# A change to a kernel

A Trainium2 kernel in raw Bass. Each change is traced through the code before it is run; then its result is given, and at the end why.

## The inputs

From the reference program:

~~~python
D_MODEL = 1024
BATCH = 1
SEQ = 512
DEPTH = 1
DEC_BATCH = 8
DEC_SEQ = 4
PAST_LEN = 4096
PAGE_SIZE = 128
N_META = 16
D_CONV = D_MODEL // 2
CONV_W = 31
N_HEADS = 8
HEAD_DIM = 64
D_ATTN = N_HEADS * HEAD_DIM
IDX_HEADS = 8
IDX_DIM = 64
TOP_K_MAX = 256
N_BUCKETS = 32
MAX_EXACT = N_BUCKETS // 2
REL_MAX_DIST = 128
D_FF = 2816
FFN_CONV_W = 3
Q_BLOCK = 64
EPS = 1e-6
ATTN_SCALE = HEAD_DIM ** -0.5
IDX_SCALE = (IDX_HEADS * IDX_DIM) ** -0.5
N_IN = 2 * D_CONV + 3 * D_ATTN + IDX_HEADS * IDX_DIM + IDX_DIM + IDX_HEADS + 2 * D_MODEL
kernel_name = 'hybrid_conformer_dsa_convffn_step'
_drawn_inputs = setup_inputs
def setup_inputs(seed: int = 0) -> dict:
    key = jax.random.key(seed)
    ks = jax.random.split(key, 32)
    n_pages = PAST_LEN // PAGE_SIZE
    n_used = DEC_BATCH * n_pages
    n_pool = n_used + n_used // 4
    def nrm(k, shape, s):
        return jax.random.normal(k, shape, jnp.float32) * s
    return {
        'x_prompt': nrm(ks[0], (BATCH, SEQ, D_MODEL), 1.0),
        'x_sample': nrm(ks[1], (DEC_BATCH, DEC_SEQ, D_MODEL), 1.0),
        'cache_k': nrm(ks[2], (DEPTH, n_pool, PAGE_SIZE, N_HEADS, HEAD_DIM), 1.0),
        'cache_v': nrm(ks[3], (DEPTH, n_pool, PAGE_SIZE, N_HEADS, HEAD_DIM), 1.0),
        'cache_idx_k': nrm(ks[4], (DEPTH, n_pool, PAGE_SIZE, IDX_DIM), 1.0),
        'page_table': jax.random.permutation(ks[5], n_pool)[:n_used].reshape(DEC_BATCH, n_pages).astype(jnp.int32),
        'state_conv': nrm(ks[6], (DEPTH, DEC_BATCH, CONV_W - 1, D_CONV), 0.5),
        'state_ffn_conv': nrm(ks[7], (DEPTH, DEC_BATCH, FFN_CONV_W - 1, D_FF), 1.0),
        'meta_tokens': nrm(ks[8], (N_META, D_MODEL), 1.0),
        'g_attn_norm': 1.0 + nrm(ks[9], (DEPTH, D_MODEL), 0.02),
        'w_in': nrm(ks[10], (DEPTH, D_MODEL, N_IN), D_MODEL ** -0.5),
        'conv_w': nrm(ks[11], (DEPTH, CONV_W, D_CONV), CONV_W ** -0.5),
        'conv_b': nrm(ks[12], (DEPTH, D_CONV), 0.02),
        'conv_ln_g': 1.0 + nrm(ks[13], (DEPTH, D_CONV), 0.02),
        'conv_ln_b': nrm(ks[14], (DEPTH, D_CONV), 0.02),
        'w_a_out': nrm(ks[15], (DEPTH, D_CONV, D_MODEL), D_CONV ** -0.5),
        'q_norm_g': 1.0 + nrm(ks[16], (DEPTH, HEAD_DIM), 0.02),
        'k_norm_g': 1.0 + nrm(ks[17], (DEPTH, HEAD_DIM), 0.02),
        'rel_bias': nrm(ks[18], (N_BUCKETS, N_HEADS), 0.5),
        'w_b_out': nrm(ks[19], (DEPTH, D_ATTN, D_MODEL), D_ATTN ** -0.5),
        'w_o': nrm(ks[20], (DEPTH, D_MODEL, D_MODEL), D_MODEL ** -0.5),
        'g_ffn_norm': 1.0 + nrm(ks[21], (DEPTH, D_MODEL), 0.02),
        'w_up': nrm(ks[22], (DEPTH, D_MODEL, 2 * D_FF), D_MODEL ** -0.5),
        'ffn_conv_w': nrm(ks[23], (DEPTH, FFN_CONV_W, D_FF), FFN_CONV_W ** -0.5),
        'ffn_conv_b': nrm(ks[24], (DEPTH, D_FF), 0.02),
        'w_down': nrm(ks[25], (DEPTH, D_FF, D_MODEL), D_FF ** -0.5),
    }
def setup_inputs(seed=0):
    import zlib
    import numpy as np
    out = dict(_drawn_inputs(seed))
    spreads = {}
    factors = {'conv_b': 4.132,
     'conv_ln_g': 6.946,
     'conv_ln_b': 8.0,
     'q_norm_g': 8.0,
     'k_norm_g': 8.15,
     'g_ffn_norm': 2.707,
     'ffn_conv_b': 5.733,
     'rel_bias': 3.137}
    for name, (base, spread) in spreads.items():
        noise = np.random.default_rng([zlib.crc32(name.encode()), seed]).standard_normal(out[name].shape)
        drawn = base * np.exp(spread * noise) if base else spread * noise
        out[name] = __import__('jax').numpy.asarray(drawn.astype(out[name].dtype))
    for name, factor in factors.items():
        out[name] = (out[name] * factor).astype(out[name].dtype)
    return out
~~~

## The kernel

This version passes the check below. Parts that the changes do not touch are left out, as marked.

~~~python
from contextlib import ExitStack
import numpy as np
import concourse.bass as bass
from concourse import mybir
# ... lines 5 to 10 stand in the diff
ACT = mybir.ActivationFunctionType
AX = mybir.AxisListType
D_MODEL, SEQ, DEC_BATCH, DEC_SEQ = 1024, 512, 8, 4
PAST_LEN, PAGE_SIZE, N_META = 4096, 128, 16
D_CONV, CONV_W, N_HEADS, HEAD_DIM = 512, 31, 8, 64
IDX_DIM, TOP_K, N_BUCKETS, REL_MAX_DIST = 64, 256, 32, 128
D_FF, FFN_CONV_W, EPS = 2816, 3, 1e-6
ATTN_SCALE = HEAD_DIM ** -0.5
IDX_SCALE = (N_HEADS * IDX_DIM) ** -0.5
NS = DEC_BATCH * DEC_SEQ
NPR = SEQ + N_META
T = NS + NPR
HALF = T // 2
P = 128
NT = -(-T // P)
ROWS = [min(P, T - P * r) for r in range(NT)]
KM = D_MODEL // P
KC = D_CONV // P
# ... lines 29 to 31 left out
BIG = 1e30
NPAGE = PAST_LEN // PAGE_SIZE
SUB = P // NPAGE
JT = PAST_LEN // P
SEGS = 4
REACH = 480
TOEP = REACH + P
# ... lines 39 to 48 left out
def _pack_layout():
    at = 0
# ... lines 51 to 62 left out
def shape_constants():
# ... lines 64 to 99 left out
    toep = np.zeros((N_BUCKETS + 1, TOEP + P - 1), np.float32)
# ... lines 101 to 107 left out
    return pack, toep, new
# ... lines 109 to 126 left out
def build_in(nc, IN, OUT, ctx):
    def sem(name):
        return ctx.enter_context(nc.semaphore(name))
    def scratch(name, shape, dt=F32):
        return nc.dram_tensor(name, shape, dt, kind="Internal").ap()
    top = [16512]
    def region(nbytes):
        at = top[0]
        top[0] += -(-nbytes // 32) * 32
        assert top[0] <= 229368, top[0]
        return at
    class Place:
# ... lines 139 to 145 stand in the diff
            return t
    fixed = Place(region(16128), 16128)
    XN = region(KM * T * 4)
    WR = region(2 * 16384)
    LONG = region(17920 + 10240 + 11232 + 33600)
    QKT, VN, IDX, ATT = LONG, LONG + 17920, LONG + 28160, LONG + 39392
    M1 = region(KM * T * 4)
    SGB = region(KM * T * 4)
    SEL = region(4 * T * 4)
# ... lines 155 to 157 left out
    g64 = fixed("g64", [P, 2, HEAD_DIM])
# ... lines 159 to 173 left out
    ident, ones = C("ident"), C("ones")
    conv_col = cols[:, 0:KC * 34].rearrange("p (c k) -> p c k", k=34)
# ... lines 176 to 181 left out
    qT, kT = q("qT", [P, KC, T]), q("kT", [P, KC, T])
    vnat = Place(VN, 10240)("vnat", [P, NT, 512])
# ... lines 184 to 188 left out
    q = Place(ATT, 33600)
    xnat = q("xnat", [P, NT, D_MODEL])
    xjunk = q("xjunk", [P, D_MODEL])
    q = Place(M1, 2 * KM * T * 4)
    rows_conv, rows_ffn, rows_norm = q("rows_conv", [34, D_CONV]), q("rows_ffn", [4, D_FF]), q("rows_norm", [2, D_MODEL])
    toep_hot, toep_row = q("toep_hot", [N_BUCKETS + 1, TOEP + P - 1]), q("toep_row", [N_HEADS, TOEP + P - 1])
    q = Place(ATT, 33600)
    kraw = q("kraw", [P, JT * IDX_DIM])
    kselT = [q(f"kselT{i}", [P, JT // 2, P]) for i in range(2)]
    prod = q("prod", [P, JT, NS])
    qis = q("qis", [P, DEC_BATCH, 2, NS])
    wB = q("wB", [P, DEC_BATCH, N_HEADS * DEC_SEQ])
    q = Place(ATT, 33600)
    gluT = q("gluT", [P, KC, GLU_T])
    hT = q("hT", [P, KC, T])
# ... lines 204 to 206 left out
    q = Place(ATT, 33600)
    toep = q("toep", [P, N_HEADS, TOEP])
    pr = [q(f"pr{i}", [P, T]) for i in range(2)]
    pT = q("pT", [P, NT, P])
    hotk = [q("hotk0", [N_BUCKETS, DEC_SEQ, TOP_K + NS])]
    psnew = q("psnew", [NS, P])
    q = Place(M1, KM * T * 4)
    m1 = q("m1", [P, KM, T])
    sgb = Place(SGB, KM * T * 4)("sgb", [P, KM, T])
    x2T = Place(SGB, KM * T * 4)("x2T", [P, KM, T])
    q = Place(M1, 2 * KM * T * 4)
    q = Place(SGB, KM * T * 4)
# ... lines 219 to 224 stand in the diff
    tapped = [nc.alloc_sbuf_tensor_at(f"tapped{i}", [P, T], F32, offset=at) for i, at in enumerate((SA + 8448 + CONV_W * P * 4, IDX + (NT - 1) * T * 4))]
    HOT = P // 2
    q = Place(IDX, 11232)
    hot_a, hot_b = [q("hot_a0", [P, HOT, 16], F16)], [q("hot_b0", [P, HOT, 48], F16)]
    q = Place(SA, 26700)
    hot_a.append(q("hot_a1", [P, HOT, 16], F16))
    hot_b.append(q("hot_b1", [P, HOT, 48], F16))
    q = Place(SA, 26700)
    segS = q("segS", [P, 1024 + NS])
    junk = q("junk", [P, 1024 + NS])
    qdup = nc.alloc_sbuf_tensor_at("qdup", [NS, N_HEADS, 2, IDX_DIM], F32, offset=q.at)
# ... lines 236 to 239 left out
    q = Place(SA, 26700)
# ... lines 241 to 243 left out
    q = Place(XN, KM * T * 4)
# ... lines 245 to 250 left out
    q = Place(WR + 16384, 16384)
    tokB = [q(f"tokB{i}", [N_BUCKETS, 4 * TOP_K]) for i in range(2)]
    hotk.append(q("hotk1", [N_BUCKETS, DEC_SEQ, TOP_K + NS]))
    hi_at, lo_at = Place(XN, KM * T * 4), Place(M1, KM * T * 4)
    xnH, xnL = hi_at("xnH", [P, KM, T], F32R), lo_at("xnL", [P, KM, T], F32R)
    wraw, wlo, whi = [], [], []
    for i in range(3):
        at = LONG + 16384 * i
# ... lines 259 to 261 left out
    q = Place(SEL, 4 * T * 4 + 26700)
    atail = q("atail", [P, NF, 18])
    fst = q("fst", [P, NF, 16])
    ychunk = [nc.alloc_sbuf_tensor_at(f"ychunk{i}", [P, NT, P], F32, offset=q.at + NT * P * 4 * i) for i in range(2)]
# ... lines 266 to 270 left out
    spots += [q.at + tile * i for i in range((q.end - q.at) // tile)]
# ... lines 272 to 284 left out
    oT = qT
    def st(a, n=1):
        return stat[:, a:a + n]
    ws = stat[:, 0:NT * 8].rearrange("p (r h) -> p r h", h=8)
    ssq, rms = st(40, 8), st(48, 8)
    rm2, rm3 = st(56, 8), st(64, 8)
    offj = st(72, JT)
    thr_need = st(104, 2 * NS)
# ... lines 293 to 299 stand in the diff
    G = [nc.alloc_psum_tensor(f"G{i}", [P, 2, 512], F32) for i in range(2)]
    TB = nc.alloc_psum_tensor("TB", [P, 2, 512], F32)
    UB = nc.alloc_psum_tensor("UB", [P, 2, 512], F32)
    w_in = IN["w_in"][0].rearrange("(k p) n -> p k n", p=P)
    w_up = IN["w_up"][0].rearrange("(k p) n -> p k n", p=P)
    w_dn = IN["w_down"][0].rearrange("(k p) n -> p k n", p=P)
# ... lines 306 to 311 left out
    blocks.append(("ya", KC, D_MODEL, [(0, D_MODEL, IN["w_a_out"][0].rearrange("(k p) n -> p k n", p=P))]))
    blocks.append(("yb", KC, D_MODEL, [(0, D_MODEL, IN["w_b_out"][0].rearrange("(k p) n -> p k n", p=P))]))
# ... lines 314 to 321 left out
    def fview(buf, i):
        k, n, _ = fblocks[i]
# ... lines 324 to 328 left out
    products += [(k, c) for c in range(KC) for k in ("a", "g")]
    products += [("ga", n) for n in range(4, KM)] + [("cv", c) for c in range(2)] + [(k, n) for k in ("gb", "ya") for n in range(KM)]
    products += [("at", a) for a in range(NT * N_HEADS)]
# ... lines 332 to 341 left out
    for key in products:
        if key[0] not in ("at", "cv", "ua", "ub", "dn"):
# ... lines 344 to 349 left out
    g_ready, g_freed = sem("g_ready"), [sem("g_freed0"), sem("g_freed1")]
    s_pack, s_rows, s_misc = sem("s_pack"), sem("s_rows"), sem("s_misc")
    s_x = [sem(f"s_x{r}") for r in range(NT)]
    s_out = sem("s_out")
    s_y = [sem("s_y0"), sem("s_y1")]
    names = """cols_ready cols_done toep_ready toep_done toep_scr toep_loaded x_sq x_scaled x_trans xn_done qk_nat
# ... lines 356 to 364 stand in the diff
        hot_page dve_tap pool_tap pool_product diag_w_ready diag_used qis_clear""".split()
    S = {n: sem(n) for n in names}
    k_stored = [sem("k_stored0"), sem("k_stored1")]
    s_kraw = sem("s_kraw")
    s_tok = [sem("s_tok0"), sem("s_tok1")]
    s_qb = [sem(f"s_qb{i}") for i in range(4)]
# ... lines 371 to 375 left out
    scr_toep = scratch("scr_toep", [N_HEADS, TOEP + P - 1])
# ... lines 377 to 387 left out
    def tiles(r):
        return P * r, ROWS[r]
    def att_tile(r):
        t0, n = tiles(r)
        first = max(t0, NS)
        return first, t0 + n - first, t0 + n - NS, REACH - (first - NS)
# ... lines 394 to 403 left out
    def freed(eng, key):
        eng.wait_ge(g_freed[turn[key] % 2], turn[key] // 2 + 1)
    def bank(key):
        return G[turn[key] % 2], (g_freed[turn[key] % 2], turn[key] // 2 + 1)
# ... lines 408 to 413 left out
    COMPARE = 32
# ... lines 415 to 431 left out
    def out_rows(eng, prompt, decode, src, done, which):
        for r in which:
# ... lines 434 to 437 left out
            else:
                a = P * r - NS
                eng.dma_start(prompt[a:a + ROWS[r]], x[0:ROWS[r]]).then_inc(done, 16)
# ... lines 441 to 453 left out
    def _(sp):
        sp.dma_start(pack[:, :], IN["c_pack"]).then_inc(s_pack, 16)
        for dst, src in ((rows_norm[0:1, :], IN["g_attn_norm"]), (rows_norm[1:2, :], IN["g_ffn_norm"]),
# ... lines 457 to 460 left out
            sp.dma_start(dst, src).then_inc(s_rows, 16)
        for i in range(SUB):
            sp.dma_start(page_i[i::SUB, :], IN["page_table"].rearrange("b n -> n b"), allow_slow_non_contiguous=True).then_inc(s_misc, 16)
        for i, name in enumerate(("q_norm_g", "k_norm_g")):
            sp.dma_start(g64[:, i, :], bass.AP(IN[name].tensor, 0, [[0, P], [1, HEAD_DIM]])).then_inc(s_misc, 16)
        def lists(b):
            sp.wait_ge(S["list_ready"], 2 * (b + 1))
            sp.dma_start(scr_row[b].rearrange("(q a c) -> a q c", q=4, a=16), row_list[:, :, :]).then_inc(S["list_stored"], 16)
            sp.dma_start(scr_tok[b].rearrange("(q a c) -> a q c", q=4, a=16), tok_list[:, :, :]).then_inc(S["list_stored"], 16)
            sp.wait_ge(S["list_stored"], 32 * (b + 1))
            sp.dma_start(gather_row[:, b, :], scr_row[b].rearrange("(x p) -> p x", p=P), allow_slow_non_contiguous=True).then_inc(S["list_loaded"], 16)
        for i, (name, k, n, parts) in enumerate(blocks):
# ... lines 473 to 475 left out
            if name == "yb":
                conv_done(sp)
                sp.wait_ge(S["prompt_mask"], NT - 1)
                sp.wait_ge(S["nat_trans"], 3 * NT)
                for buf in range(2):
                    sp.wait_ge(k_stored[buf], 16 * (4 - 2 * buf))
                sp.wait_ge(s_out, 16 * 2 * (NT + 1))
                sp.wait_ge(S["q_stored"], 16)
                for t in range(NS):
                    if t >= 4:
                        sp.wait_ge(S["qk_done"], t - 3)
                    sp.dma_start(qB[:, t % 4, :], bass.AP(scr_q.tensor, t * 512, [[0, P], [1, 512]])).then_inc(s_qb[t % 4], 16)
# ... lines 488 to 494 stand in the diff
                ready(sp, ("yb", 0))
                sp.dma_start(fstn[:, :], IN["state_ffn_conv"][0].rearrange("b e c -> (b e) c")).then_inc(S["fst_loaded"], 16)
            if i >= 2:
                sp.wait_ge(g_ready, last_use[blocks[i - 2][0]] + 1)
            for a, b, src in parts:
                sp.dma_start(ring(i, k, n)[:, :, a:b], src).then_inc(w_loaded[i % 2], 16)
        ready(sp, ("yb", KM - 1))
        for i, (k, n, parts) in enumerate(fblocks):
            if 3 <= i < NF + 3:
                ready(sp, ("ub", i - 3))
            elif i >= NF + 3 and (i - 3 - NF) % 2:
                ready(sp, ("dn", (i - 3 - NF) // 2))
            elif i >= NF + 3:
                sp.wait_ge(S["dn_half"], (i - 3 - NF) // 2 + 1)
            for a, b, src in parts:
                sp.dma_start(fview(wraw, i)[:, :, a:b], src).then_inc(f_loaded[i % 3], 16)
    @block.tensor
    def _(pe):
        def begin(key):
# ... lines 514 to 516 left out
            if key[0] not in ("at", "cv", "ua", "ub", "dn"):
                at = block_at[block_of(key)]
                pe.wait_ge(w_loaded[at % 2], loads_at[at])
# ... lines 520 to 522 left out
        def natural(key, n):
            r = key[1]
            t0, rows = tiles(r)
# ... lines 526 to 594 left out
        for r in range(NT):
# ... lines 596 to 598 left out
            pe.transpose(TB[:, 1, 0:rows], kinat[0:rows, r, 0:2 * IDX_DIM], ident[0:rows, 0:rows]).then_inc(S["t1_ready"], 1)
# ... lines 600 to 633 left out
        for h in range(N_HEADS):
            lo = 64 * (h % 2)
# ... lines 636 to 646 left out
        for i in range(4 * N_HEADS):
            r, h = 1 + i // N_HEADS, i % N_HEADS
            t0, rows, seen, _ = att_tile(r)
            if i >= 2:
                pe.wait_ge(S["pi_relu"], i - 1)
            buf, lo = (TB, UB)[i % 2], 64 * (h % 2)
# ... lines 653 to 704 left out
        for i in range(2 * KC):
            if i >= 1:
                pe.wait_ge(S["st_done"], i)
            pe.transpose(TB[:, 0, 0:120], stn[:, i // KC, (i % KC) * P:(i % KC + 1) * P], ident[0:120, 0:120]).then_inc(S["st_ready"], 1)
        taps_done = [0]
        def conv_taps(count):
            for _ in range(count):
# ... lines 712 to 715 left out
                half, at = divmod(k, TAPS_A)
# ... lines 717 to 730 left out
        pe.wait_ge(S["st_done"], 2 * KC)
# ... lines 732 to 743 left out
        pe.wait_ge(S["st_done"], 2 * KC)
        freed(pe, ("a", KC - 1))
        for i, (a, b, _) in enumerate(CONV_ROWS):
            if i >= 1:
                pe.wait_ge(S["cvo_done"], i)
            for c in range(KC):
                last = pe.transpose(TB[0:b - a, 0, c * P:(c + 1) * P], gluT[:, c, a:b], ident)
            last.then_inc(S["cvo_ready"], 1)
        for n in range(4):
            transposed(("gb", n), KM, 512, (n % 4) * P, xnT)
        for stage in range(2):
            if stage == 0:
                conv_done(pe)
            else:
                pe.wait_ge(S["ln_sq"], KC)
            for i, (a, b) in enumerate(halves()):
                for c in range(KC):
                    src = hT[:, c, a:b] if stage == 0 else gluT[:, c, a:b]
                    last = pe.matmul(UB[:, i, 0:b - a], ones, src, start=(c == 0), stop=(c == KC - 1))
            last.then_inc(S["ln_mm"], 1)
            for n in range(4 + 2 * stage, 6 + 2 * stage):
                transposed(("gb", n), KM, 512, (n % 4) * P, xnT)
        pe.wait_ge(S["silu_done"], KC)
        for n in range(KM):
            transposed(("ya", n), KC, D_MODEL, n * P, hT)
        def logits(a):
# ... lines 770 to 790 stand in the diff
                                    ident[0:rows, 0:rows])
            last.then_inc(S["at_trans"], 1)
        def weighted_sum(a):
# ... lines 794 to 813 stand in the diff
            if bb == 0 and g:
                pe.wait_ge(S["pv_masked"], g)
            for qq in range(DEC_SEQ):
                i = DEC_SEQ * bb + qq
                last = pe.matmul(UB[:, 1, 0:TOP_K + NS], relpad[:, 120 - 8 * i:248 - 8 * i], hotk[b % 2][:, qq, :],
                                 start=(i == 0), stop=(i == 15))
            last.then_inc(S["hotk_used"], 1)
        def group_logits(g):
            rows = slice(g * P, (g + 1) * P)
            pe.wait_ge(S["qk_done"], 16 * (g + 1))
            if g:
                pe.wait_ge(S["ov_done"], g)
            for c in range(2):
                pe.transpose(TB[:, 1, c * P:(c + 1) * P], lgat[:, g, c, :], ident)
            pe.transpose(TB[:, 1, 256:288], lnew[:, rows], ident[0:NS, 0:NS])
            pe.matmul(TB[:, 1, 300:301], C("spread", NS)[:, rows], nold[0:NS], start=True, stop=True)
            pe.matmul(TB[:, 1, 304:336], C("spread", NS)[:, rows], newneg[:, :], start=True, stop=True).then_inc(S["grp_lt"], 1)
        def group_probs(g):
            pe.wait_ge(S["grp_prob"], g + 1)
            for c in range(2):
                pe.transpose(TB[:, 1, c * P:(c + 1) * P], lts[:, c * P:(c + 1) * P], ident)
            pe.transpose(TB[0:NS, 1, 256:384], lts[:, 256:288], ident).then_inc(S["grp_pt"], 1)
        def values_sum(i):
            g, il = i // 16, i % 16
            if il == 0:
                pe.wait_ge(S["grp_ptd"], g + 1)
                pe.matmul(UB[:, 1, :], psnew[:, :], vnat[0:NS, 0, :], start=True, stop=False, skip_group_check=True).then_inc(S["new_used"], 1)
            buf, arrived, count = value_buffer(i)
            pe.wait_ge(arrived, count)
            at = 32 * (il // 4)
            for c in range(2):
                last = pe.matmul(UB[at:at + 32, 1, :], psT[:, c, il, :], buf[:, c, :], start=False, stop=(il == 15 and c == 1), skip_group_check=True)
            last.then_inc(S["pv_used"], 1)
        def group_out(g):
            pe.wait_ge(S["pv_masked"], g + 1)
            for c in range(KC):
                last = pe.matmul(TB[:, 1, c * 16:(c + 1) * 16], ovm[:, c * P:(c + 1) * P], C("token_of"), start=True, stop=True)
            last.then_inc(S["ov_ready"], 1)
        pe.wait_ge(S["newhot_loaded"], 32)
        pe.wait_ge(S["relpad_done"], 2)
        logits(0)
        logits(1)
        for a in range(NT * N_HEADS):
            turn_probs(a)
# ... lines 858 to 863 stand in the diff
                group_logits(AT_LOGITS[a])
            if a in AT_PROBS:
                group_probs(AT_PROBS[a])
            if a in AT_VALUES:
# ... lines 868 to 879 stand in the diff
        pe.wait_ge(S["xres_loaded"], 16 * X_PIECES)
        def square_sum(n):
            pe.wait_ge(S["x2_sq"], n + 1)
            for i, (a, b) in enumerate(halves()):
                last = pe.matmul(UB[:, i, 0:b - a], ones, sq560[:, a:b], start=(n == 0), stop=(n == KM - 1))
            last.then_inc(S["x2_mm"], 1)
        for n in range(KM):
            out, w = begin(("wo", n)), weights(("wo", n), KM, 512)
            for i, (a, b) in enumerate(halves()):
                for k in range(KM):
                    last = pe.matmul(out[:, i, 0:b - a], w[:, k, (n % 4) * P:(n % 4 + 1) * P], m1[:, k, a:b], start=(k == 0), stop=(k == KM - 1))
                    for r in range(NT if k == 0 else 0):
                        t0, rows = tiles(r)
                        c, d = max(t0, a), min(t0 + rows, b)
                        if c < d:
                            pe.matmul(out[:, i, c - a:d - a], xres[0:rows, r, n * P:(n + 1) * P], ident[0:rows, c - t0:d - t0],
# ... lines 896 to 901 left out
        for f in range(NF):
            last = pe.transpose(TB[:, f // 11, (f % 11) * 16:(f % 11 + 1) * 16], fstn[:, f * P:(f + 1) * P], ident[0:16, 0:16])
# ... lines 904 to 927 left out
        def out_trans(n):
# ... lines 929 to 931 left out
            for r in range(NT):
                t0, rows = tiles(r)
# ... lines 934 to 954 left out
    def _(dve):
        step = InOrder(dve, S["dv_own"])
# ... lines 957 to 966 left out
        def xn_out(r):
            t0, rows = tiles(r)
# ... lines 969 to 1018 left out
        for i in range(4 * N_HEADS):
            r, h = 1 + i // N_HEADS, i % N_HEADS
            _, rows, seen, u0 = att_tile(r)
# ... lines 1022 to 1026 left out
        def search_step():
# ... lines 1028 to 1039 left out
            for r in range(1, NT):
                _, rows, seen, _ = att_tile(r)
                at = r - 1 if i == COMPARE else r + 3
# ... lines 1043 to 1061 left out
        for s, key in enumerate(SLOTS):
            kind, r = key
            if kind in "qk":
                t0, rows = tiles(r)
# ... lines 1066 to 1069 left out
                step(dve.tensor_reduce(ssq[0:rows, 0:8], natsq[0:rows, :].rearrange("p (h d) -> p h d", d=64), AX.X, ALU.add), S["kin_done"])
                step(dve.tensor_scalar(v, ssq[0:rows, 0:8], 1.0 / HEAD_DIM, EPS, ALU.mult, ALU.add))
# ... lines 1072 to 1078 left out
                step(dve.tensor_tensor(dst, src[0:rows, 0, :].rearrange("p (h d) -> p h d", d=64), y.unsqueeze(2).to_broadcast([rows, 8, 64]), ALU.mult), free)
                gain = g64[0:rows, "qk".index(kind), :].unsqueeze(1).to_broadcast([rows, 8, 64])
                step(dve.tensor_tensor(dst, dst, gain, ALU.mult), S["qk_nat"])
            if kind == "g":
                src, free = bank(("a", r))
                freed(dve, key)
                a3 = src[:, :, 0:HALF]
                decode = gluT[:, r, GLU:].rearrange("p (b e) -> p b e", b=DEC_BATCH)[:, :, EXT:]
                if r == 0:
                    for c in range(KC):
# ... lines 1089 to 1093 left out
            for _ in range(bis_after[key]):
                search_step()
        for r in range(1, NT):
            _, rows, seen, _ = att_tile(r)
            sc, thr = sel[0:rows, r - 1, NS:NS + seen], bitsP[0:rows, r - 1:r].bitcast(F32)
            at_thr, rank = junk[0:rows, 0:seen], compared[0:rows, r - 1, 0:seen]
            step(dve.tensor_scalar(at_thr, sc, thr, None, ALU.is_equal))
# ... lines 1101 to 1107 stand in the diff
        step(dve.tensor_copy(thr_need[0:NS, 2:4], TB[0:NS, 1, 32:34]))
        step(dve.tensor_copy(natS[0:NS, :], thr_need[0:NS, 2:4]))
        thr32, need32 = natS[0:NS, 0:1], natS[0:NS, 1:2]
        step(dve.tensor_scalar(diag[:, 0:NS], ident[0:NS, 0:NS], thr32, None, ALU.mult))
        step(dve.tensor_scalar(diag[:, NS:], ident[0:NS, 0:NS], need32, None, ALU.mult), S["diag_ready"])
        new_in, at32, cum32, m32 = newsc[:, :], newm[:, 0:NS], newm[:, NS:2 * NS], newm[:, 2 * NS:]
# ... lines 1114 to 1117 left out
        def spread_j(x):
            return x.unsqueeze(2).to_broadcast([P, NS, JT])
        def v3(x):
            return x[:, :].rearrange("p (t j) -> p t j", j=JT)
        def prefix(src, dst, which):
            step(dve.tensor_tensor_scan(dst[:, :], src[:, :], src[:, :], 0.0, ALU.add, ALU.max))
            step(dve.tensor_tensor(scan_base, v3(dst)[:, :, 0], v3(src)[:, :, 0], ALU.subtract))
            step(dve.tensor_tensor(scan_tot, v3(dst)[:, :, JT - 1], scan_base, ALU.subtract), S["rank_ready"])
            dve.wait_ge(S["rank_mm"], which)
            step(dve.tensor_tensor(scan_base, TB[:, 1, 128:128 + NS], scan_base, ALU.subtract))
# ... lines 1128 to 1131 left out
        step(dve.tensor_copy(eqtot[0:NS], TB[0:NS, 1, 192:193]))
# ... lines 1133 to 1135 left out
        step(dve.tensor_scalar(cum32, cum32, eqtot[0:NS], need32, ALU.add, ALU.is_le))
# ... lines 1137 to 1147 left out
        for x in range(2 * DEC_BATCH):
# ... lines 1149 to 1152 left out
            one, other = hot_a[i], hot_b[i]
            step(dve.tensor_tensor(one[:, :, :], tai[:, part].unsqueeze(2).to_broadcast([P, HOT, 16]), iota, ALU.is_equal), free=True)
            step(dve.tensor_tensor(other[:, :, 0:16], tci[:, part].unsqueeze(2).to_broadcast([P, HOT, 16]), iota, ALU.is_equal))
            for qq in range(2):
                keys = slice(qq * JT, (qq + 1) * JT)
                step(dve.tensor_tensor(other[:, keys, 32:48], other[:, keys, 0:16], offj.unsqueeze(2).to_broadcast([P, JT, 16]), ALU.mult),
# ... lines 1159 to 1162 left out
        dve.wait_ge(S["st_done"], 2 * KC)
# ... lines 1164 to 1177 left out
        dve.wait_ge(S["ln_mm"], 1)
        for c in range(KC):
            step(dve.scalar_tensor_tensor(halved(hT[:, c, :]), UB[:, :, 0:HALF], -1.0 / D_CONV, halved(hT[:, c, :]), ALU.mult, ALU.add), S["ln_ready"])
        dve.wait_ge(S["ln_mm"], 2)
        step(dve.tensor_scalar(halved(lnt[:, 0, :]), UB[:, :, 0:HALF], 1.0 / D_CONV, EPS, ALU.mult, ALU.add))
        rsqrt(lnt[:, 1, :], lnt[:, 0, :], lnt[:, 2, :])
# ... lines 1184 to 1203 stand in the diff
            dve.wait_ge(s_qb[i % 4], 16 * (i // 4 + 1))
            x = ksel[i % 4]
            step(dve.tensor_tensor(x[:, :, :], x[:, :, :], qB[:, qq, :].unsqueeze(1).to_broadcast([P, 2, 512]), ALU.mult))
            col = (i % 16) * 8
            for c in range(2):
                last = dve.tensor_reduce(lgat[:, g, c, col:col + 8], x[:, c, :].rearrange("p (h d) -> p h d", d=64), AX.X, ALU.add)
# ... lines 1210 to 1212 left out
        for n in range(KM):
            src, free = bank(("ya", n))
            ready(dve, ("ya", n))
            freed(dve, ("ga", n))
# ... lines 1217 to 1219 left out
        def hot_buckets(b):
            dve.wait_ge(s_tok[b % 2], 16 * (b // 2 + 1))
            if b >= 2:
                dve.wait_ge(S["hotk_used"], b - 1)
# ... lines 1224 to 1228 left out
            step(dve.scalar_tensor_tensor(hot, away, C("bucket_lo", N_BUCKETS), hot, ALU.is_ge, ALU.mult), S["hotk_ready"])
        def group_max(g):
            dve.wait_ge(S["grp_scaled"], g + 1)
            step(dve.tensor_copy(nolds, TB[:, 1, 300:301]))
            step(dve.tensor_scalar(negs[:, 0:TOP_K], C("pos"), nolds, -BIG, ALU.is_ge, ALU.mult), free=True)
            step(dve.tensor_copy(negs[:, TOP_K:], TB[:, 1, 304:336]), free=True)
            step(dve.tensor_tensor(lts[:, :], UB[:, 1, 0:288], lts[:, :], ALU.add))
            step(dve.tensor_tensor(lts[:, :], lts[:, :], negs[:, :], ALU.add))
            step(dve.tensor_reduce(gmx, lts[:, :], AX.X, ALU.max, negate=True), S["grp_max"])
        def group_prob(g):
            dve.wait_ge(S["grp_exp"], g + 1)
            step(dve.reciprocal(gsum, gsum))
            step(dve.tensor_scalar(lts[:, :], lts[:, :], gsum, None, ALU.mult), S["grp_prob"])
        def group_out(g):
            dve.wait_ge(S["pv_used"], 16 * (g + 1))
            own = C("head_of").unsqueeze(2).to_broadcast([P, N_HEADS, HEAD_DIM])
            step(dve.tensor_tensor(ovm[:, :].rearrange("p (h d) -> p h d", d=HEAD_DIM), UB[:, 1, :].rearrange("p (h d) -> p h d", d=HEAD_DIM), own, ALU.mult), S["pv_masked"])
            dve.wait_ge(S["ov_ready"], g + 1)
            step(dve.tensor_copy(oT[:, :, 16 * g:16 * g + 16], TB[:, 1, 0:64].rearrange("p (c i) -> p c i", i=16)), S["ov_done"])
        ready(dve, ("gb", KM - 1))
        step(dve.memset(psT[:, :, :, :], 0.0), S["psT_clear"])
# ... lines 1250 to 1260 stand in the diff
                hot_buckets(AT_HOT[a])
            if a in AT_LOGITS:
                group_max(AT_LOGITS[a])
            if a in AT_PROBS:
# ... lines 1265 to 1270 stand in the diff
            step(dve.tensor_tensor(fview(wlo, i), fview(wraw, i), fview(whi, i).bitcast(F32), ALU.subtract), S["f_split"])
        for n in range(KM):
            src, free = bank(("yb", n))
            ready(dve, ("yb", n))
            freed(dve, ("gb", n))
            step(dve.tensor_tensor(halved(sgb[:, n, :]), src[:, :, 0:HALF], halved(sgb[:, n, :]), ALU.mult), free)
            step(dve.tensor_tensor(m1[:, n, :], m1[:, n, :], sgb[:, n, :], ALU.add), S["yb_done"])
        for i in range(3):
            low_weights(i)
        dve.wait_ge(S["x2_mm"], KM)
        step(dve.tensor_scalar(halved(rstd560[:, :]), UB[:, :, 0:HALF], 1.0 / D_MODEL, EPS, ALU.mult, ALU.add))
        rsqrt(rt560[:, :], rstd560[:, :], sq560[:, :])
        for n in range(KM + 1):
# ... lines 1284 to 1287 left out
            if n >= 1:
                dve.wait_ge(S["xn2_high"], n)
                step(dve.tensor_tensor(xnL[:, n - 1, :], acv[(n - 1) % 2][:, :], xnH[:, n - 1, :].bitcast(F32), ALU.subtract), S["xn2_done"], free=True)
# ... lines 1291 to 1293 left out
        def ffn_conv(f):
# ... lines 1295 to 1298 left out
            if f >= 2:
                freed(dve, ("ub", f - 2))
# ... lines 1301 to 1333 left out
    def _(act):
        step = InOrder(act, S["act_own"])
# ... lines 1336 to 1346 left out
        def take_nat(i, dst, r):
            t0, rows = tiles(r)
# ... lines 1349 to 1380 left out
        for r in range(NT):
            t0, rows = tiles(r)
# ... lines 1383 to 1408 left out
        for i in range(4 * N_HEADS):
            r = 1 + i // N_HEADS
            _, rows, seen, _ = att_tile(r)
# ... lines 1412 to 1414 left out
            flat = (TB, UB)[i % 2][0:rows, :, :].rearrange("p a b -> p (a b)")[:, 0:seen]
# ... lines 1416 to 1436 left out
        for i in range(2 * KC):
            half, c = i // KC, i % KC
            act.wait_ge(S["st_ready"], i + 1)
# ... lines 1440 to 1445 left out
        for x in range(2 * DEC_BATCH):
# ... lines 1447 to 1450 left out
            act.activation(other[:, :, 16:32], other[:, :, 0:16], ACT.Copy, scale=C("page_of")).then_inc(S["hot_page"], 1)
# ... lines 1452 to 1455 left out
        for i, (a, b, batches) in enumerate(CONV_ROWS):
            act.wait_ge(S["cvo_ready"], i + 1)
            if i >= 1:
                act.wait_ge(S["cvo_stored"], 16 * stored)
            step(act.activation(cvo[0:b - a, :], TB[0:b - a, 0, :], ACT.Copy), S["cvo_done"])
            if not batches:
                act.dma_start(OUT["p_conv"][0, 0], cvo[0:EXT, :]).then_inc(S["cvo_stored"], 16)
                stored += 1
            for m, batch in enumerate(batches):
                p0 = m * (EXT + DEC_SEQ) + DEC_SEQ
                act.dma_start(OUT["s_conv"][0, batch], cvo[p0:p0 + EXT, :]).then_inc(S["cvo_stored"], 16)
# ... lines 1467 to 1471 left out
        act.wait_ge(S["cvo_ready"], len(CONV_ROWS))
        for c in range(KC):
            act.wait_ge(S["ln_ready"], c + 1)
            step(act.activation(gluT[:, c, 0:T], hT[:, c, :], ACT.Square), S["ln_sq"], free=True)
        for n in range(4, KM):
            gate("gb", n)
        for c in range(KC):
            act.wait_ge(S["ln_ready"], KC + c + 1)
            step(act.activation(hT[:, c, :], hT[:, c, :], ACT.Silu, bias=conv_col[:, c, 33:34], scale=conv_col[:, c, 32:33]), S["silu_done"], free=True)
        act.wait_ge(S["cvo_stored"], 16 * (1 + DEC_BATCH))
        ready(act, ("ya", KM - 1))
        act.wait_ge(S["toep_scr"], 16)
        act.dma_start(toep[:, :, :], bass.AP(scr_toep.tensor, 0, [[1, P], [TOEP + P - 1, N_HEADS], [1, TOEP]])).then_inc(S["toep_loaded"], 16)
        act.wait_ge(S["new_lg"], 1)
        for a in range(2):
            last = act.activation(lnew[:, :].rearrange("p (t h) -> p h t", h=N_HEADS)[:, a::2],
# ... lines 1488 to 1502 stand in the diff
            act.wait_ge(S["grp_max"], g + 1)
            step(act.activation(lts[:, :], lts[:, :], ACT.Exp, bias=gmx, accum_out=gsum), S["grp_exp"], free=True)
        def group_turn(g):
            act.wait_ge(S["grp_pt"], g + 1)
            act.wait_ge(S["psT_clear"], 1)
            x = TB[:, 1, 0:256].rearrange("p (c i h) -> p c i h", c=2, h=N_HEADS)
            for m in range(4):
                act.activation(psT[:, :, m::4, 8 * m:8 * m + 8], x[:, :, m::4, :], ACT.Copy)
            step(act.activation(psnew[:, :], TB[0:NS, 1, 256:384], ACT.Copy), S["grp_ptd"], free=True)
        act.wait_ge(S["pr_clear"], 2)
# ... lines 1513 to 1522 stand in the diff
            if a >= 1:
                act.wait_ge(S["at_pv"], a)
            full, width = min(r + 1, 4), P if rows > 64 else rows
            last = act.activation(pT[:, 0:full, 0:rows], UB[:, 0, 0:4 * width].rearrange("p (c t) -> p c t", t=width)[:, 0:full, 0:rows], ACT.Copy)
# ... lines 1527 to 1539 stand in the diff
        for n in range(KM):
            src, free = bank(("wo", n))
            ready(act, ("wo", n))
            step(act.activation(x2T[:, n, :].rearrange("p (i t) -> p i t", i=2), src[:, :, 0:HALF], ACT.Copy), free)
            if n >= 1:
                act.wait_ge(S["x2_mm"], n)
            step(act.activation(sq560[:, :], x2T[:, n, :], ACT.Square), S["x2_sq"], free=True)
# ... lines 1547 to 1549 left out
        step(act.activation(fst[:, :, :].rearrange("p (a f) e -> p a f e", a=2),
                            TB[:, :, 0:11 * 16].rearrange("p a (f e) -> p a f e", e=16), ACT.Copy), S["fst_done"])
        def up_in(f):
            src, free = bank(("ua", f))
# ... lines 1554 to 1558 left out
            act.activation(ext[:, :, 0:FEXT], fst[:, f, :].rearrange("p (b e) -> p b e", e=FEXT), ACT.Copy)
            act.activation(ext[:, :, FEXT:], src[:, 0, 0:NS].rearrange("p (b e) -> p b e", b=DEC_BATCH), ACT.Copy)
            act.activation(x[:, FEXT:FEXT + HALF - NS], src[:, 0, NS:HALF], ACT.Copy)
            step(act.activation(x[:, FEXT + HALF - NS:AEXT], src[:, 1, 0:HALF], ACT.Copy), free)
            step(act.activation(atail[:, f, 0:FEXT], x[:, AEXT - FEXT:AEXT], ACT.Copy), S["ua_in"], free=True)
            step(act.activation(atail[:, f, FEXT:].rearrange("p (b e) -> p b e", e=FEXT), ext[:, :, DEC_SEQ:], ACT.Copy), S["ua_in"], free=True)
        def high_hidden(f):
            freed(act, ("ub", f))
            step(act.activation(hfH[f][:, :], hf[f][:, :], ACT.Copy), S["hf_high"], free=True)
# ... lines 1568 to 1598 left out
    def _(pool):
# ... lines 1600 to 1642 left out
        pool.wait_ge(S["prompt_mask"], NT - 1)
        pool.wait_ge(S["st_done"], 2 * KC)
# ... lines 1645 to 1647 left out
        def tap_product(k):
            a, b = conv_views(POOL_CHUNK, k)
            to, to_dec = (out, dec) if k == 0 else conv_out(tapped[k % 2])
            bias = w[:, 31:32] if k == 0 else 0.0
# ... lines 1652 to 1654 left out
            pool.tensor_scalar(to, a, w[:, k:k + 1], bias, ALU.mult, ALU.add).then_inc(S["pool_product"], 1)
# ... lines 1656 to 1679 left out
        def values(i):
            if 20 <= i < 24:
                pool.wait_ge(S["qk_done"], NS)
            elif i >= 4:
                pool.wait_ge(S["pv_used"], i - 3 if i < 20 else i - 7)
            gather(v_rows, value_buffer(i)[0], value_buffer(i)[1], i)
        def tokens(b):
            if b >= 2:
                pool.wait_ge(S["hotk_ready"], b - 1)
            pool.dma_start(tokB[b % 2][:, :], bass.AP(scr_tok.tensor, 4 * TOP_K * b, [[0, N_BUCKETS], [1, 4 * TOP_K]])).then_inc(s_tok[b % 2], 16)
        pool.wait_ge(S["prompt_mask"], NT - 1)
# ... lines 1691 to 1703 left out
        pool.wait_ge(S["cvo_stored"], 16 * (1 + DEC_BATCH))
# ... lines 1705 to 1732 left out
        for n in range(KM):
# ... lines 1734 to 1738 left out
            pool.dma_start(OUT["y_prompt"][0, head + 3 * P:, c], y[0:ROWS[4], 4, :]).then_inc(done, 16)
# ... lines 1740 to 1742 left out
        pool.wait_ge(S["cvo_stored"], 16 * (1 + DEC_BATCH))
# ... lines 1744 to 1764 left out
    for name, shape in _OUTS:
# ... lines 1766 to 1769 left out
~~~

## The check

Each version is built for the chip and then run in the instruction-level simulator with its race detector on. The run must end, and the outputs must be finite and agree with the reference within bounds. A version can fail by a data race, a semaphore race, a deadlock, NaN or inf, wrong values, a read of memory that it has not written, or a refusal by the build. The simulator fills memory that was never written with NaN and refuses most reads of bytes that still belong to an earlier tile.

## Change 1, to the kernel above

~~~diff
--- before.py
+++ after.py
@@ -5,6 +5,7 @@
 F32 = mybir.dt.float32
 F32R = mybir.dt.float32r
 F16 = mybir.dt.float16
+BF16 = mybir.dt.bfloat16
 I32 = mybir.dt.int32
 U32 = mybir.dt.uint32
 ALU = mybir.AluOpType
@@ -139,7 +140,7 @@
         def __init__(self, at, size):
             self.at, self.end = at, at + size
         def __call__(self, name, shape, dt=F32):
-            n = int(np.prod(shape[1:])) * (2 if dt == F16 else 4)
+            n = int(np.prod(shape[1:])) * (2 if dt in (F16, BF16) else 4)
             t = nc.alloc_sbuf_tensor_at(name, shape, dt, offset=self.at)
             self.at += -(-n // 32) * 32
             assert self.at <= self.end, (name, self.at, self.end)
@@ -219,6 +220,10 @@
     scoreT = q("scoreT", [P, NS, JT])
     ta, tb, tc = q("ta", [P, NS * JT]), q("tb", [P, NS * JT]), q("tc", [P, NS * JT])
     sel = Place(SEL, 4 * T * 4)("sel", [P, 4, T])
+    q = Place(SEL, 4 * T * 4)
+    selb = q("selb", [P, 4, T], BF16)
+    identb = q("identb", [P, P], BF16)
+    onat = q("onat", [P, 512])
     compared = Place(IDX, 11232)("compared", [P, NT - 1, T])
     TAPS_A = 16
     diag_w = [nc.alloc_sbuf_tensor_at(f"diag_w{i}", [P, TAPS_A - i, P], F32, offset=SA + 8448 + TAPS_A * P * 4 * i) for i in range(2)]
@@ -293,7 +298,8 @@
     scan_base, scan_tot = st(168, NS), st(200, NS)
     cntS, needS, nold = st(232), st(233), st(234)
     cntP, posP, needP = st(236, 4), st(240, 4), st(244, 4)
-    mxs, sums, rinv, posS, eqtot = st(248, 2), st(250, 2), st(252, 2), st(254), st(255)
+    mxs, posS, eqtot = st(248, 2), st(254), st(255)
+    sums, rinv = st(264, 16), st(280, 8)
     gmx, gsum, nolds = st(256), st(257), st(258)
     natS = st(260, 2)
     diag = spare[0:NS, 0:2 * NS]
@@ -356,9 +362,9 @@
         qk_sq nat_trans nat_done t1_ready t1_done w_diag q_stored ki_trans ki_done sc_ready sc_done newsc_ready
         seg_ready seg_done newcol_done pi_ready pi_relu pi_acc cnt_ready bis_ready diag_ready bcast_ready
         rank_ready rank_mm hot_ready cmp_ready cmp_free list_ready list_stored list_loaded qk_done stn_loaded
-        st_ready st_done cvo_ready cvo_done cvo_stored ln_sq ln_mm ln_ready silu_done at_max at_prob at_trans
-        at_pT at_pv at_o new_lg new_done hotk_ready hotk_used grp_lt grp_scaled grp_max grp_exp grp_prob grp_pt
-        grp_ptd pv_used new_used pv_masked ov_ready ov_done at_rinv psT_clear pr_clear yb_done x2_sq x2_mm
+        st_ready st_done cvo_ready cvo_done cvo_stored ln_sq ln_mm ln_ready silu_done at_trans
+        at_pT at_pv at_o o_turned oT_done new_lg new_done hotk_ready hotk_used grp_lt grp_scaled grp_max grp_exp grp_prob grp_pt
+        grp_ptd pv_used new_used pv_masked ov_ready ov_done at_exp psT_clear pr_clear yb_done x2_sq x2_mm
         xn2_done fst_ready fst_done fst_loaded ua_in ua_conv ua_silu xres_loaded y_trans y_nat tail_trans
         tail_done dv_own act_own kin_done q_dup newsc_done newcol_ready pair_ready pick_ready pages_done
         relpad_done prompt_mask newhot_loaded f_high f_split xn2_val xn2_high hf_high hf_split dn_half hot_raw
@@ -488,7 +494,7 @@
             if name == "wo0":
                 sp.wait_ge(S["new_used"], 2)
             if name == "wo1":
-                sp.wait_ge(S["at_o"], NT * N_HEADS)
+                sp.wait_ge(S["at_o"], NT)
                 for r in range(NT):
                     for p0, m, src in x_rows(r):
                         sp.dma_start(xres[p0:p0 + m, r, :], src).then_inc(S["xres_loaded"], 16)
@@ -770,21 +776,21 @@
             r, h = a // N_HEADS, a % N_HEADS
             t0, rows, seen, _ = att_tile(r)
             out, lo = begin(("at", a)), 64 * (h % 2)
-            u0 = att_tile(r)[3]
             for c in range(0, seen, 512):
                 d = min(c + 512, seen)
                 x = out[0:rows, c // 512, 0:d - c]
-                pe.matmul(x, qT[lo:lo + 64, h // 2, t0:t0 + rows], kT[lo:lo + 64, h // 2, NS + c:NS + d], start=True, stop=False)
+                last = pe.matmul(x, qT[lo:lo + 64, h // 2, t0:t0 + rows], kT[lo:lo + 64, h // 2, NS + c:NS + d], start=True, stop=r == 0)
                 if r:
-                    pe.matmul(x, ident[:, 0:rows], sel[:, r - 1, NS + c:NS + d], start=False, stop=False)
-                last = pe.matmul(x, ident[:, 0:rows], toep[:, h, TOEP - u0 - d:TOEP - u0 - c][:, ::-1], start=False, stop=True)
+                    last = pe.matmul(x, identb[:, 0:rows], selb[:, r - 1, NS + c:NS + d], start=False, stop=True)
             last.then_inc(g_ready, 1)
         def turn_probs(a):
             r = a // N_HEADS
             _, rows, _, _ = att_tile(r)
-            pe.wait_ge(S["at_prob"], a + 1)
+            pe.wait_ge(S["at_exp"], a + 1)
             if a >= 1:
                 pe.wait_ge(S["at_pT"], a)
+            if a % N_HEADS == 1 and r:
+                pe.wait_ge(S["oT_done"], r)
             step = P if rows > 64 else rows
             for k in range(r + 1):
                 last = pe.transpose(UB[0:ROWS[k], 0, k * step:k * step + rows], pr[a % 2][0:rows, k * P:k * P + ROWS[k]],
@@ -794,20 +800,25 @@
             r, h = a // N_HEADS, a % N_HEADS
             _, rows, _, _ = att_tile(r)
             pe.wait_ge(S["at_pT"], a + 1)
-            if a >= 1:
-                pe.wait_ge(S["at_o"], a)
-            lo = 64 * (h % 2)
+            if h == 0 and r:
+                pe.wait_ge(S["at_o"], r)
             for k in range(r + 1):
-                last = pe.matmul(TB[lo:lo + 64, 0, 0:rows], vnat[0:ROWS[k], k, h * 64:(h + 1) * 64], pT[0:ROWS[k], k, 0:rows],
+                last = pe.matmul(TB[0:rows, 0, h * 64:(h + 1) * 64], pT[0:ROWS[k], k, 0:rows], vnat[0:ROWS[k], k, h * 64:(h + 1) * 64],
                                  start=(k == 0), stop=(k == r))
             last.then_inc(S["at_pv"], 1)
+        def turn_out(r):
+            _, rows, _, _ = att_tile(r)
+            pe.wait_ge(S["at_o"], r + 1)
+            for c in range(KC):
+                last = pe.transpose(UB[:, 0, c * P:c * P + rows], onat[0:rows, c * P:(c + 1) * P], ident[0:rows, 0:rows])
+            last.then_inc(S["o_turned"], 1)
         pe.wait_ge(S["cvo_done"], len(CONV_ROWS))
         for h in range(N_HEADS):
             lo = 64 * (h % 2)
             last = pe.matmul(TB[0:NS, h % 2, h // 2 * NS:(h // 2 + 1) * NS], kT[lo:lo + 64, h // 2, 0:NS], qT[lo:lo + 64, h // 2, 0:NS], start=True, stop=True)
         last.then_inc(S["new_lg"], 1)
         pe.wait_ge(S["new_done"], 1)
-        pe.wait_ge(S["toep_loaded"], 16)
+        pe.wait_ge(S["prompt_mask"], NT)
         def bias(b):
             g, bb = b // GROUP, b % GROUP
             pe.wait_ge(S["hotk_ready"], b + 1)
@@ -858,6 +869,8 @@
             if a + 2 < NT * N_HEADS:
                 logits(a + 2)
             weighted_sum(a)
+            if a % N_HEADS == 0 and a:
+                turn_out(a // N_HEADS - 1)
             if a in AT_BIAS:
                 bias(AT_BIAS[a])
             if a in AT_LOGITS:
@@ -868,12 +881,12 @@
                 values_sum(AT_VALUES[a])
             if a in AT_OUT:
                 group_out(AT_OUT[a])
-        pe.wait_ge(S["at_o"], NT * N_HEADS)
-        pe.wait_ge(S["at_pT"], NT * N_HEADS)
+        turn_out(NT - 1)
         for i in range(1 + max(AT_VALUES.values()), NS):
             values_sum(i)
         group_out(1)
         pe.wait_ge(S["ov_done"], 2)
+        pe.wait_ge(S["oT_done"], NT)
         for n in range(KM):
             transposed(("yb", n), KC, D_MODEL, n * P, oT)
         pe.wait_ge(S["yb_done"], KM)
@@ -1101,7 +1114,10 @@
             step(dve.tensor_tensor_scan(rank, at_thr, at_thr, 0.0, ALU.add, ALU.max))
             step(dve.scalar_tensor_tensor(rank, rank, needP[0:rows, r - 1:r], at_thr, ALU.is_le, ALU.mult))
             step(dve.scalar_tensor_tensor(rank, sc, thr, rank, ALU.is_gt, ALU.add))
-            step(dve.tensor_scalar(sc, rank, 1.0, BIG, ALU.subtract, ALU.mult), S["prompt_mask"])
+            if rows < P:
+                step(dve.memset(selb[:, r - 1, :], 0.0))
+            step(dve.tensor_scalar(selb[0:rows, r - 1, NS:NS + seen], rank, 1.0, BIG, ALU.subtract, ALU.mult), S["prompt_mask"])
+        step(dve.tensor_copy(identb[:, :], ident), S["prompt_mask"])
         step(dve.tensor_copy(thr_need[:, 0:1], bitsS[:, 0:1].bitcast(F32)))
         step(dve.tensor_copy(thr_need[:, 1:2], needS), S["pair_ready"])
         dve.wait_ge(S["pick_ready"], 1)
@@ -1184,20 +1200,25 @@
         for c in range(KC):
             step(dve.tensor_tensor(hT[:, c, :], hT[:, c, :], lnt[:, 1, :], ALU.mult), S["ln_ready"])
         def at_max(a):
-            r = a // N_HEADS
-            _, rows, seen, _ = att_tile(r)
-            src, _ = bank(("at", a))
+            r, h = a // N_HEADS, a % N_HEADS
+            _, rows, seen, u0 = att_tile(r)
+            src, free = bank(("at", a))
             ready(dve, ("at", a))
+            if a >= 2:
+                dve.wait_ge(S["at_trans"], a - 1)
             flat = src[0:rows, :, :].rearrange("p a b -> p (a b)")[:, 0:seen]
-            largest = mxs[0:rows, a % 2:a % 2 + 1]
-            step(dve.tensor_reduce(largest, flat, AX.X, ALU.max, negate=True))
-            step(dve.tensor_scalar(largest, largest, ATTN_SCALE, None, ALU.mult), S["at_max"])
-        def at_prob(a):
-            r = a // N_HEADS
-            _, rows, seen, _ = att_tile(r)
-            freed(dve, ("at", a))
-            one = rinv[0:rows, a % 2:a % 2 + 1]
-            step(dve.reciprocal(one, sums[0:rows, a % 2:a % 2 + 1]), S["at_rinv"])
+            bias = toep[0:rows, h, TOEP - u0 - seen:TOEP - u0][:, ::-1]
+            step(dve.tensor_tensor_reduce(pr[a % 2][0:rows, NS:NS + seen], flat, bias, -ATTN_SCALE, BIG * BIG, ALU.add, ALU.min,
+                                          accum_out=mxs[0:rows, a % 2:a % 2 + 1]), free, free=True)
+        def at_out(r):
+            _, rows, _, _ = att_tile(r)
+            dve.wait_ge(S["at_pv"], N_HEADS * (r + 1))
+            if r:
+                dve.wait_ge(S["o_turned"], r)
+            which = N_HEADS * (r % 2)
+            step(dve.reciprocal(rinv[0:rows, :], sums[0:rows, which:which + N_HEADS]))
+            step(dve.tensor_tensor(onat[0:rows, :].rearrange("p (h d) -> p h d", d=HEAD_DIM), TB[0:rows, 0, :].rearrange("p (h d) -> p h d", d=HEAD_DIM),
+                                   rinv[0:rows, :].unsqueeze(2).to_broadcast([rows, N_HEADS, HEAD_DIM]), ALU.mult), S["at_o"], free=True)
         def key_product(i):
             g, qq = i // 16, i % 4
             dve.wait_ge(s_ksel[i % 4], 32 * (i // 4 + 1))
@@ -1250,11 +1271,13 @@
         ready(dve, ("ya", KM - 1))
         for i in range(2):
             step(dve.memset(pr[i][:, 0:NS], 0.0), S["pr_clear"])
+        dve.wait_ge(S["toep_loaded"], 16)
         at_max(0)
         for a in range(NT * N_HEADS):
-            at_prob(a)
             if a + 1 < NT * N_HEADS:
                 at_max(a + 1)
+            if a % N_HEADS == 0 and a:
+                at_out(a // N_HEADS - 1)
             if a + EARLY_KEYS < NS:
                 key_product(a + EARLY_KEYS)
             if a in AT_HOT:
@@ -1265,6 +1288,7 @@
                 group_prob(AT_PROBS[a])
             if a in AT_OUT:
                 group_out(AT_OUT[a])
+        at_out(NT - 1)
         group_out(1)
         def low_weights(i):
             dve.wait_ge(S["f_high"], i + 1)
@@ -1488,15 +1512,19 @@
                                   TB[0:NS, a, 0:4 * NS].rearrange("p (h t) -> p h t", t=NS), ACT.Copy)
         step(last, S["new_done"], free=True)
         def at_exp(a):
-            r = a // N_HEADS
+            r, h = a // N_HEADS, a % N_HEADS
             _, rows, seen, _ = att_tile(r)
-            act.wait_ge(S["at_max"], a + 1)
-            if a >= 2:
-                act.wait_ge(S["at_trans"], a - 1)
-            src, free = bank(("at", a))
-            flat = src[0:rows, :, :].rearrange("p a b -> p (a b)")[:, 0:seen]
-            step(act.activation(pr[a % 2][0:rows, NS:NS + seen], flat, ACT.Exp, bias=mxs[0:rows, a % 2:a % 2 + 1], scale=ATTN_SCALE,
-                                accum_out=sums[0:rows, a % 2:a % 2 + 1]), free, free=True)
+            freed(act, ("at", a))
+            if h == 0 and r >= 2:
+                act.wait_ge(S["at_o"], r - 1)
+            x, which = pr[a % 2][0:rows, NS:NS + seen], N_HEADS * (r % 2) + h
+            step(act.activation(x, x, ACT.Exp, bias=mxs[0:rows, a % 2:a % 2 + 1], scale=-1.0,
+                                accum_out=sums[0:rows, which:which + 1]), S["at_exp"], free=True)
+        def take_out(r):
+            t0, rows, _, _ = att_tile(r)
+            act.wait_ge(S["o_turned"], r + 1)
+            src = UB[:, 0, :].rearrange("p (c t) -> p c t", t=P)[:, :, 0:rows]
+            step(act.activation(oT[:, :, t0:t0 + rows], src, ACT.Copy), S["oT_done"], free=True)
         def group_scale(g):
             act.wait_ge(S["grp_lt"], g + 1)
             step(act.activation(lts[:, :], TB[:, 1, 0:288], ACT.Copy, scale=ATTN_SCALE), S["grp_scaled"], free=True)
@@ -1513,10 +1541,7 @@
         at_exp(0)
         for a in range(NT * N_HEADS):
             r, h = a // N_HEADS, a % N_HEADS
-            t0, rows, seen, _ = att_tile(r)
-            act.wait_ge(S["at_rinv"], a + 1)
-            x = pr[a % 2][0:rows, NS:NS + seen]
-            step(act.activation(x, x, ACT.Copy, scale=rinv[0:rows, a % 2:a % 2 + 1]), S["at_prob"], free=True)
+            _, rows, _, _ = att_tile(r)
             if a + 1 < NT * N_HEADS:
                 at_exp(a + 1)
             act.wait_ge(S["at_trans"], a + 1)
@@ -1527,13 +1552,13 @@
             if r == 4:
                 last = act.activation(pT[0:ROWS[4], 4, 0:rows], UB[0:ROWS[4], 0, 4 * width:4 * width + rows], ACT.Copy)
             step(last, S["at_pT"], free=True)
-            act.wait_ge(S["at_pv"], a + 1)
-            lo = 64 * (h % 2)
-            step(act.activation(oT[lo:lo + 64, h // 2, t0:t0 + rows], TB[lo:lo + 64, 0, 0:rows], ACT.Copy), S["at_o"], free=True)
+            if h == 0 and r:
+                take_out(r - 1)
             if a in AT_LOGITS:
                 group_scale(AT_LOGITS[a])
             if a in AT_PROBS:
                 group_turn(AT_PROBS[a])
+        take_out(NT - 1)
         def high_weights(i):
             act.wait_ge(f_loaded[i % 3], f_loads[i])
             step(act.activation(fview(whi, i), fview(wraw, i), ACT.Copy), S["f_high"], free=True)
~~~

### Trace

1. Hunks in order.
- `BF16` added; `Place` sizes it at 2 bytes.
- `selb` [P,4,T] bf16, `identb`, `onat` placed over `SEL`, the bytes of `sel`.
- `sums` moves to st(264,16), `rinv` to st(280,8).
- Semaphores: `at_max at_prob at_rinv` out; `o_turned oT_done at_exp` in.
- SP: `at_o` wait becomes `NT`.
- PE `logits`: bias matmul dropped, mask through `identb`/`selb`.
- PE `turn_probs`: waits `at_exp`, `oT_done`.
- PE `weighted_sum`: output `TB[0:rows, 0, h*64:...]`; `turn_out` into `UB[:, 0]`; `prompt_mask >= NT` replaces `toep_loaded`.
- PE loop and tail: `turn_out` calls, `oT_done >= NT`.
- DVE mask: memset, write to `selb`, copy to `identb`.
- DVE `at_max` (`tensor_tensor_reduce` into `pr`, frees G), `at_out`, loop.
- ACT `at_exp` in place on `pr`, `take_out`, loop.

2. Numbers. NS=32, T=560, NT=5, ROWS=[128,128,128,128,48]. `att_tile`: r=0 rows 96, seen 96; r=1 to 3 rows 128, seen 224, 352, 480; r=4 rows 48, seen 528. SEL holds 8960 bytes: `selb` 4480 + `identb` 256 + `onat` 2048 = 6784, fits. `rinv` ends at column 288 of `stat`; the shape of `stat` is left out.

3. Does `selb` overwrite `sel` rows still to be read? `sel` row j starts at byte 2240j. `selb` row j starts at 1120j, written from 1120j+64. Trip r=1 writes 64..512 after reading `sel` row 0. r=2 writes 1184..1888 (row 0). r=3 writes 2304..3264 (row 1, read at r=2). r=4 memsets 3360..4480 (row 1). `identb` 4480..4736 lies in row 2, read at r=3. Each write follows the reads through `step`. The body of `InOrder` is left out. No live row is lost.

4. Reads of `selb`. r=1 to 3 write all 128 partitions over the columns read. For r=4 the memset covers partitions 48..127. Masked value (0-1)·1e30 is representable in bf16, and the 0/1 identity is exact. Both matmul operands are bf16. `prompt_mask` reaches 4+1=5, and PE waits `NT`. The waits at `NT - 1` still mean four masks.

5. `onat` at SEL+4736..6784 is first written by `at_out(0)`, on DVE after the mask loop. Do other users of those bytes collide? At SEL, `ychunk` covers them, while `atail` and `fst` end below; all three belong to the FFN stage, after `yb`, which follows `oT_done >= NT`.

6. `pr` chain. `at_max(a)` waits `at_trans >= a-1`, so the transposes of a-2 have finished with `pr[a%2]`. Those waited `at_exp >= a-1`, so `mxs[a%2]` has been read too. `at_exp(a)` waits `freed(("at", a))`, now raised by DVE alone. Value: x = -(logit+bias)·scale, accumulator min = -max·scale, exp(-x + min) = exp(scale·(l - max)). The removed matmul added `toep` unscaled through `ident[:, 0:rows]`, which is the same sum. The argument order of `tensor_tensor_reduce` is not printed, and the Trainium skill does not say; no verdict rests on it. It has one PSUM input, G, which is legal on DVE. `toep_loaded` is now waited on by DVE, its reader.

7. `sums`. The slot set r%2 is rewritten at r+2. `at_exp` waits `at_o >= r-1`, i.e. `at_out(r-2)` done. The reciprocal in `at_out(r)` follows `at_pv >= 8(r+1)`, which is behind the last `at_pT` and every `at_exp` of that tile. Both directions are ordered.

8. TB bank 0. Each head is its own group in disjoint columns, run in sequence. The Trainium skill, "PSUM — Partial Sum Buffer", states that a first matmul clears the written-bits of the bank and not the data, so finished heads keep their values. `at_out(r)` reads after `at_pv >= 8(r+1)`. `weighted_sum(8(r+1))` waits `at_o >= r+1` before writing again.

9. UB bank 0, PE side. At a=8 PE issues `turn_probs(8)`, `logits(10)`, `weighted_sum(8)` (waits `at_pT >= 9`), then `turn_out(0)`. ACT's copy of `UB[:, 0]` into `pT` is complete before the transposes overwrite it. `take_out(0)` waits `o_turned >= 1`. `turn_probs(9)` waits `oT_done >= 1`. In the tail, `turn_out(4)` follows `weighted_sum(39)` with `at_pT >= 40`, which replaces the removed wait. The columns read, c·128+0..rows, are those written.

10. `oT` is `qT`. `take_out(r)` writes columns t0..t0+rows of tile r. The logits of tile r end at a=8r+7, complete before `at_max` and so before `at_o`. Later logits read other columns. Decode columns 0..32 are untouched, since t0=32 for r=0.

11. Is there a cycle at a=8? DVE: `at_max(9)` needs `logits(9)` (issued at PE trip 7) and `at_trans >= 8`; then `at_out(0)` needs `at_pv >= 8`, from PE trip 7. ACT trip 8: `at_exp(9)`, copy after `at_trans >= 9`, then `take_out(0)`. PE trip 8: `logits(10)` needs G freed by `at_max(8)`; `weighted_sum(8)` needs `at_pT 9` and `at_o 1`, both available. `at_exp(16)` at ACT trip 15 needs `at_o >= 1`, long met. Tail: `at_out(4)` needs `at_pv 40` and `o_turned 4`; all counts end at 5.

12. Cycles with the group work. DVE `group_out(g)` at trip a waits for PE trip a, which needs `at_exp(a)` and `at_pT a+1`. ACT reaches that copy after `at_exp(a+1)`, needing `at_max(a+1)`, issued earlier in the same DVE trip, as is `at_out`. ACT `group_scale` at trip a waits PE trip a. The `AT_*` tables are left out, but each new dependency points to an earlier position in the same trip or to an earlier trip. In the tail DVE runs `at_out(4)` before `group_out(1)`, and PE runs `turn_out(4)` before `values_sum`. ACT `take_out(4)` follows its last trip. The orders agree.

13. Removed waits. The per-head `at_o` wait went; TB is covered in step 8. `pT` rewrite still waits `at_pv >= a`. First `pr` write: it now comes from DVE `at_max(0)`, after DVE's own `pr` memset, which follows `ready(("ya", KM-1))`. `pr` overlays `hT` in ATT. DVE also waits `toep_loaded`, whose DMA ACT issues after `cvo_stored`, the Silu steps and `ya`, so the earlier ACT ordering is inherited. SP's `xres` load after `at_o >= 5` follows `at_pv >= 40`, so the last `vnat`, `pT`, `toep` and `pr` reads are done. The place of `xres` is left out. `take_out(4)` still writes `qT` afterwards, and `turn_out(4)` reads `onat`.

14. Consecutive semaphore increments. `o_turned` r+1 cannot fire before `at_o r+1`, and `turn_probs` has waited `oT_done r`. `at_exp` a+2 needs `at_max(a+1)`, which is independent of PE's wait at a+1; all increments come from one engine by 1, so the count is unambiguous. The bf16 matmul accumulates in fp32 PSUM, the legal form.

15. Forecast. No printed line gives a fault. The riskiest new access is `turn_out` writing `UB[:, 0]` between two uses by `turn_probs`. It is closed by `pe.wait_ge(S["at_pT"], a + 1)` before it and `pe.wait_ge(S["oT_done"], r)` after it. The remaining risks lie in lines left out, the width of `stat` and the place of `xres`, and in the builder's handling of the bf16 matmul and of `tensor_tensor_reduce`. A pass is expected.

Verdict before the run: it passes the check (chance of passing: 62 in 100).

### Result

The version passed the check. It also gave the right result on a Trainium2 chip.

## Why change 1 passed

A near version read memory that it had not written, or went out of bounds:

~~~text
RuntimeError: Attempt to read data for sbuf tensor selb_111 (id: 68) accessed memory that's potentially conflicting with
  - sel_110 (line 144, 
~~~

From that version to this one:

~~~diff
--- before.py
+++ after.py
@@ -1115,4 +1115,6 @@
             step(dve.scalar_tensor_tensor(rank, rank, needP[0:rows, r - 1:r], at_thr, ALU.is_le, ALU.mult))
             step(dve.scalar_tensor_tensor(rank, sc, thr, rank, ALU.is_gt, ALU.add))
+            if rows < P:
+                step(dve.memset(selb[:, r - 1, :], 0.0))
             step(dve.tensor_scalar(selb[0:rows, r - 1, NS:NS + seen], rank, 1.0, BIG, ALU.subtract, ALU.mult), S["prompt_mask"])
         step(dve.tensor_copy(identb[:, :], ident), S["prompt_mask"])
~~~

The exposed place is the new mask read in `logits`: `pe.matmul(x, identb[:, 0:rows], selb[:, r - 1, NS + c:NS + d], ...)` takes all 128 partitions of `selb`, while the mask loop writes only `selb[0:rows, r - 1, NS:NS + seen]`. For r=1 to 3 rows is 128 and the two match. For r=4 rows is 48, so partitions 48..127 of `selb` row 3 get no mask. The columns read, 32..559, are bytes 3424 to 4480 of `SEL`, inside `sel` row 1 (2240 to 4480).

`if rows < P: step(dve.memset(selb[:, r - 1, :], 0.0))` writes them under the new name, after trip r=2 has read that row, and `pe.wait_ge(S["prompt_mask"], NT)` holds PE until the loop and the `identb` copy are done.

The near version lacks only that memset. Its message names a read of `selb_111` conflicting with `sel_110`; the instruction is not named, but this matmul is the only reader of `selb` in the change, and the memset runs only at r=4, the one trip of the loop with `rows < P`. The rule comes from the message and the stated check: bytes that still belong to an earlier tensor may as a rule not be read by such a matmul, even where `identb` weights them by zero. The earlier kernel read `sel` under its own name, so no such conflict arose. On a chip, fp32 halves read as bf16 could form NaN and spoil the sum; not run.

The trace in hindsight. Step 4 decided it: it matched writes of `selb` to the matmul's 128 partitions and saw that the memset covers 48..127 at r=4. Step 15 ranked `turn_out` as the riskiest access, while the near version's failure points at the `selb` read. Steps 2, 3, 12 and 13 rested partly on left-out lines: the width of `stat`, the body of `InOrder`, the `AT_*` tables and the place of `xres`. The pass settles these for the build and the simulator, and the chip run separately gave the right result.

To carry over. When a change places a new tensor over the bytes of an old one, compare the partitions its reader takes with those its writer fills on the short last tile. A matmul operand sliced `[:, ...]` reads all partitions of its tensor, here 128, including those the other operand weights by zero.
